# A change to a kernel

A Trainium2 kernel in raw Bass. Each change is traced through the code before it is run; then its result is given, and at the end why.

## The inputs

From the reference program:

~~~python
D_MODEL = 1024
BATCH = 1
SEQ = 512
DEPTH = 1
HEAD_DIM = 64
DIFF_WIDTH = D_MODEL // 2
NSA_WIDTH = D_MODEL - DIFF_WIDTH
DIFF_HEADS = DIFF_WIDTH // (2 * HEAD_DIM)
DIFF_V_DIM = 2 * HEAD_DIM
NSA_HEADS = NSA_WIDTH // HEAD_DIM
NSA_KV_HEADS = 2
NSA_GROUP = NSA_HEADS // NSA_KV_HEADS
CMP_BLOCK = 32
CMP_STRIDE = 16
CMP_HIDDEN = 2 * HEAD_DIM
SLC_BLOCK = 64
SLC_TOP = 16
WINDOW = 512
Q_BLOCK = 128
N_GROUPS = 8
EXPERTS_PER_GROUP = 8
N_EXPERTS = N_GROUPS * EXPERTS_PER_GROUP
TOP_K = 2
D_EXPERT = D_MODEL // 2
MOE_BLOCK = 128
NEG = -1e30
FORCE_BONUS = 1e4
EPS = 1e-6
IN_SPLITS = (DIFF_HEADS * 2 * HEAD_DIM, DIFF_HEADS * 2 * HEAD_DIM, DIFF_HEADS * DIFF_V_DIM,
             NSA_HEADS * HEAD_DIM) + (NSA_KV_HEADS * HEAD_DIM,) * 6 + (3 * NSA_HEADS,)
IN_COLS = sum(IN_SPLITS)
kernel_name = 'hymba_diffattn_nsa_hiermoe_block'
_drawn_inputs = setup_inputs
def setup_inputs(seed: int = 0) -> dict:
    key = jax.random.key(seed)
    ks = jax.random.split(key, 32)
    f32 = jnp.float32
    L, D = DEPTH, D_MODEL
    def nrm(k, shape, scale):
        return jax.random.normal(k, shape, f32) * scale
    return {
        'x': nrm(ks[0], (BATCH, SEQ, D), 1.0),
        'c': nrm(ks[1], (BATCH, D), 1.0),
        'w_ada': nrm(ks[2], (L, D, 6 * D), 0.5 * D ** -0.5),
        'b_ada': nrm(ks[3], (L, 6 * D), 0.02),
        'g_pre_mix': 1.0 + nrm(ks[4], (L, D), 0.05),
        'g_post_mix': 1.0 + nrm(ks[5], (L, D), 0.05),
        'g_pre_ffn': 1.0 + nrm(ks[6], (L, D), 0.05),
        'g_post_ffn': 1.0 + nrm(ks[7], (L, D), 0.05),
        'w_in': nrm(ks[8], (L, D, IN_COLS), D ** -0.5),
        'lam_q1': nrm(ks[9], (L, HEAD_DIM), 0.1),
        'lam_k1': nrm(ks[10], (L, HEAD_DIM), 0.1),
        'lam_q2': nrm(ks[11], (L, HEAD_DIM), 0.1),
        'lam_k2': nrm(ks[12], (L, HEAD_DIM), 0.1),
        'g_subln': 1.0 + nrm(ks[13], (L, DIFF_V_DIM), 0.05),
        'cmp_pos_k': nrm(ks[14], (L, CMP_BLOCK, HEAD_DIM), 0.1),
        'cmp_pos_v': nrm(ks[15], (L, CMP_BLOCK, HEAD_DIM), 0.1),
        'cmp_w1_k': nrm(ks[16], (L, CMP_BLOCK * HEAD_DIM, CMP_HIDDEN), (CMP_BLOCK * HEAD_DIM) ** -0.5),
        'cmp_w1_v': nrm(ks[17], (L, CMP_BLOCK * HEAD_DIM, CMP_HIDDEN), (CMP_BLOCK * HEAD_DIM) ** -0.5),
        'cmp_w2_k': nrm(ks[18], (L, CMP_HIDDEN, HEAD_DIM), CMP_HIDDEN ** -0.5),
        'cmp_w2_v': nrm(ks[19], (L, CMP_HIDDEN, HEAD_DIM), CMP_HIDDEN ** -0.5),
        'w_out': nrm(ks[20], (L, D, D), D ** -0.5),
        'w_router_grp': nrm(ks[21], (L, D, N_GROUPS), D ** -0.5),
        'b_router_grp': nrm(ks[22], (L, N_GROUPS), 0.01),
        'w_router_exp': nrm(ks[23], (L, D, N_EXPERTS), D ** -0.5),
        'b_router_exp': nrm(ks[24], (L, N_EXPERTS), 0.01),
        'w_exp_gate': nrm(ks[25], (L, N_EXPERTS, D, D_EXPERT), D ** -0.5),
        'w_exp_up': nrm(ks[26], (L, N_EXPERTS, D, D_EXPERT), D ** -0.5),
        'w_exp_down': nrm(ks[27], (L, N_EXPERTS, D_EXPERT, D), D_EXPERT ** -0.5),
    }
def setup_inputs(seed=0):
    import zlib
    import numpy as np
    out = dict(_drawn_inputs(seed))
    spreads = {}
    factors = {'g_post_ffn': 4.106,
     'lam_q1': 6.487,
     'lam_k1': 4.659,
     'cmp_pos_k': 8.0,
     'b_router_exp': 2.929}
    for name, (base, spread) in spreads.items():
        noise = np.random.default_rng([zlib.crc32(name.encode()), seed]).standard_normal(out[name].shape)
        drawn = base * np.exp(spread * noise) if base else spread * noise
        out[name] = jnp.asarray(drawn.astype(out[name].dtype))
    for name, factor in factors.items():
        out[name] = (out[name] * factor).astype(out[name].dtype)
    return out
~~~

## The kernel

This version passes the check below. Parts that the changes do not touch are left out, as marked.

~~~python
from contextlib import ExitStack
import concourse.bass as bass
from concourse import mybir
F32 = mybir.dt.float32
I32 = mybir.dt.int32
ALU = mybir.AluOpType
ACT = mybir.ActivationFunctionType
AX = mybir.AxisListType.X
P = 128
D = 1024
SEQ = 512
DC = D // P
NT = SEQ // P
HD = 64
NJ = 4
NSA_HEADS = 8
NCMP = 31
NCP = 32
CMP_BLOCK = 32
CMP_STRIDE = 16
NEG = -1e30
MAX_FLOOR = -1e20
SUM_FLOOR = 1e-30
EPS = 1e-6
LAMBDA_INIT = 0.8 - 0.6
SCALE = HD ** -0.5
NG = 8
NE = 64
NR = NG + NE
F = 512
CAP = 64
MAX_EXTRA = 2 * SEQ // (CAP + 1)
NCOL = NE + MAX_EXTRA + 1
NCMPR = SEQ // CAP - 1
NO_ROW = 1 << 14
C_DQ, C_DK, C_DV, C_NQ, C_KV = 0, 512, 1024, 1536, 2048
N_KV = 792
LEN = [P * (i + 1) for i in range(NT)]
QOFF = [P * i * (i + 1) // 2 for i in range(NT)]
TLEN = [SEQ - P * k for k in range(NT)]
TOFF = [sum(TLEN[:k]) for k in range(NT)]
NS = sum(LEN)
STEP_USES = (("A0", NT), ("A1", NT), ("NQ", 1), ("DV", 1), ("CMP", 1), ("S0", NT), ("S1", NT), ("DQ", 1),
             ("W0", NT), ("SUB", 1), ("W1", NT), ("DK", 1), ("ADA0", 1), ("ADA1", 1))
def first_uses(last):
    at, u = {}, 0
    for name, uses in STEP_USES:
        if not (last and name in ("DQ", "DK", "ADA0", "ADA1")):
            at[name] = u
            u += uses
    return at, u
USE, USES = first_uses(False)
LAST_USE, LAST_USES = first_uses(True)
PRE_USES = 20
ALL_USES = PRE_USES + (NJ - 1) * USES + LAST_USES
PRE_PROJ = 14
NBANK = 4
PRE_T = 10
T_USES = 22
N_SMALL = 13
N_CONST = 15
V_LOOP = 40
AHEAD = 1
OVF = 400
def build(nc, x, c, w_ada, b_ada, g_pre_mix, g_post_mix, g_pre_ffn, g_post_ffn, w_in,
# ... lines 66 to 68 left out
    with ExitStack() as ctx:
        def sb(name, shape, dt=F32):
            return ctx.enter_context(nc.sbuf_tensor(name, shape, dt))
        def sem(name):
            return ctx.enter_context(nc.semaphore(name))
# ... lines 74 to 79 left out
        qdn = sb("qdn", [P, 4, SEQ])
# ... lines 81 to 94 left out
        ones = sb("ones", [P, P])
# ... lines 96 to 115 left out
        kslc = sb("kslc", [P, SEQ])
# ... lines 117 to 157 left out
        addr_f = small[:, 376:384]
# ... lines 159 to 162 left out
        sidx = sb("sidx", [P, NCOL], I32)
# ... lines 164 to 170 left out
        def h2_chunk(t, c_):
            return ov[:, c_, t * P:(t + 1) * P]
# ... lines 173 to 176 left out
        sel2 = modsf[:, 2048:2560].rearrange("p (k t n) -> p k t n", k=2, t=NT)
        sel1 = [modsf[:, 2560 + b * 256:2816 + b * 256].rearrange("p (t n) -> p t n", t=NT) for b in range(2)]
# ... lines 179 to 185 left out
        eg = qn[:, 0, 64:96].rearrange("p (t e) -> p t e", t=NT)
        oh = [qn[:, 1, 0:256].rearrange("p (t e) -> p t e", t=NT),
              qn[:, 1, 256:512].rearrange("p (t e) -> p t e", t=NT)]
        lem = kd[:, 0:256].rearrange("p (t e) -> p t e", t=NT)
        sel = vd[:, :, :].rearrange("p t n -> p (t n)")[:, 0:256].rearrange("p (t e) -> p t e", t=NT)
        msum = vd[:, :, :].rearrange("p t n -> p (t n)")[:, 256:512].rearrange("p (t e) -> p t e", t=NT)
        rank = kslc[:, 0:256].rearrange("p (t e) -> p t e", t=NT)
        csum = kslc[:, 256:512].rearrange("p (t e) -> p t e", t=NT)
        cum = kwin[:, 64:128]
        iota_e = kwin[:, 128:192]
        key64 = kwin[:, 192:256]
        base_e = kwin[:, 256:320]
        slot_addr = kwin[:, 320:320 + CAP]
        rank8, base8, blk8 = kwin[:, 384:392], kwin[:, 392:400], kwin[:, 400:408]
        e8 = kwin[:, 408:416].rearrange("p (k t) -> p k t", k=2)
        over8 = kwin[:, 416:416 + 8 * NCMPR].rearrange("p (c m) -> p c m", m=NCMPR)
        oh2 = qn[:, 1, 0:512].rearrange("p (k t e) -> p k t e", k=2, t=NT)
        thr7 = kwin[:, 472:472 + NCMPR]
        kr = kwin[0:1, 480:480 + MAX_EXTRA + 1]
        pick = modsf[:, 0:512].rearrange("p (k t e) -> p k t e", k=2, t=NT)
        cmpx = modsf[:, 1024:2048]
        tri = dist[:, 0:P]
        ps = ctx.enter_context(nc.psum_tensor("ps", [P, 8, 512], F32))
        SB, TB, OD, ON = 0, 4, 6, 7
        y_d = nc.dram_tensor("y_d", (2 * 2 * SEQ, D // 2), F32, kind="Internal").ap()
        list_d = nc.dram_tensor("list_d", (CAP * NCOL, 1), I32, kind="Internal").ap()
# ... lines 212 to 218 left out
        v_step, v_loop, p_step = sem("v_step"), sem("v_loop"), sem("p_step")
# ... lines 220 to 236 left out
        eg_in, eg_out, e2_in, e2_out, m_ready, rank_full = (
            sem("eg_in"), sem("eg_out"), sem("e2_in"), sem("e2_out"), sem("m_ready"), sem("rank_full"))
        lists_empty, lists_zeroed, lists_stored, lists_loaded, addr_ready, idx_ready, over_ready = (
            sem("lists_empty"), sem("lists_zeroed"), sem("lists_stored"), sem("lists_loaded"),
            sem("addr_ready"), sem("idx_ready"), sem("over_ready"))
        sel_ready, v_moe = sem("sel_ready"), sem("v_moe")
        y_out = [sem("y_out0"), sem("y_out1")]
        idx_cp, xg_full, xg_ready, xT_full, xT_ready, gu_done, sg_ready, hid_ready, hT_full, hidT_ready, d_done, y_ready = (
            sem("idx_cp"), sem("xg_full"), sem("xg_ready"), sem("xT_full"), sem("xT_ready"), sem("gu_done"),
            sem("sg_ready"), sem("hid_ready"), sem("hT_full"), sem("hidT_ready"), sem("d_done"), sem("y_ready"))
# ... lines 247 to 261 left out
        def xn(t):
            return ovf[:, t * D:(t + 1) * D]
        def one(ap):
            return ap.rearrange("a p n -> (a p) n")
        def load_gu(eng, e, room):
            eng.dma_start(gu_rooms[room][:, 0:4096], one(wg_v[bass.ds(e, 1)])).then_inc(d_gu[room], 16)
            eng.dma_start(gu_rooms[room][:, 4096:8192], one(wu_v[bass.ds(e, 1)])).then_inc(d_gu[room], 16)
        def load_wd(eng, e, room):
            for half in range(2):
                eng.dma_start(dn_rooms[room][:, half * 2048:(half + 1) * 2048],
                              one(wd_v[bass.ds(e * 2 + half, 1)])).then_inc(d_wd[room], 16)
        def load_dqk(eng, j):
            for i, o in enumerate((C_DQ, C_DK)):
                eng.dma_start(w_slot[:, :, i * P:(i + 1) * P], w_in_v[:, :, bass.ds(j * P + o, P)]).then_inc(d_win, 16)
        def load_nv(eng, j):
            eng.dma_start(w_slot[:, :, 256:384], w_in_v[:, :, bass.ds(j * P + C_DV, P)]).then_inc(d_nv, 16)
            for hd in range(2):
                eng.dma_start(w_slot[:, :, 384 + hd * HD:448 + hd * HD],
                              w_in_v[:, :, bass.ds(j * HD + (C_NQ + hd * 256), HD)]).then_inc(d_nv, 16)
        def bank_wait(eng, j, u):
            eng.wait_ge(bank_free, j * USES + (PRE_USES + u - NBANK + 1))
        MAPS = [(0, "A0", 0), (0, "A1", 1), (1, "S0", 2), (2, "S1", 0), (1, "W0", 1), (2, "W1", 2)]
        M_A0, M_A1, M_S0, M_S1, M_W0, M_W1 = range(6)
        T_A, T_S0, T_S1, T_W0, T_C, T_W1 = range(6)
        T_FIRST = [0, 4, 8, 12, 16, 18]
        PRE_V = 2
        block = ctx.enter_context(nc.Block())
        @block.sync
        def _(sp):
# ... lines 291 to 303 left out
            def load_ada(h, half, used):
                sp.wait_ge(adacc_ready, used + AHEAD)
                sp.dma_start(ada_slot, w_ada_v[:, :, bass.ds(h * 512 + (2 * D + half * 512), 512)]).then_inc(d_ada, 16)
# ... lines 307 to 328 left out
            for i, v in enumerate((b_ada[0:1, 2 * D:3 * D], b_ada[0:1, 3 * D:4 * D], b_ada[0:1, 4 * D:5 * D],
                                   b_ada[0:1, 5 * D:6 * D], g_post_mix, g_pre_ffn, g_post_ffn)):
                sp.dma_start(bc_rows[:, i, :], v.to_broadcast([P, D])).then_inc(d_bc, 16)
            sp.wait_ge(mods_ready, 4)
            load_gu(sp, 1, 1)
# ... lines 334 to 336 left out
            load_wd(sp, 1, 1)
            sp.wait_ge(rank_full, 2)
            load_wd(sp, 2, 2)
            sp.wait_ge(lists_stored, 2 * NT * 16)
            lv = list_d.rearrange("(s n) a -> s (n a)", n=NCOL)
            sp.dma_start(sidx[0:CAP, :], lv).then_inc(lists_loaded, 16)
            sp.dma_start(sidx[CAP:P, :], lv).then_inc(lists_loaded, 16)
            def weights_after(e, room, used):
                sp.wait_ge(gu_done, used)
                load_gu(sp, e, room)
                sp.wait_ge(d_done, used)
                load_wd(sp, e, room)
            for e in range(3, 8):
                weights_after(e, e % 3 if e < 6 else e % 2, e - 2)
            with sp.Fori(0, (NE - 8) // 2) as g:
                for i in range(2):
                    weights_after(g * 2 + (8 + i), i, g * 2 + (7 + i))
            sp.wait_ge(over_ready, 2)
            n_blocks = sp.value_load(n_over[0:1, 0:1], min_val=0, max_val=MAX_EXTRA)
            def load_again(k, used):
                sp.wait_ge(over_ready, 2)
                e = sp.value_load(over_e[0:1, bass.ds(k, 1)], min_val=0, max_val=NE - 1)
                sp.wait_ge(gu_done, used)
                load_gu(sp, e, 0)
                sp.wait_ge(d_done, used)
                load_wd(sp, e, 0)
            with sp.If(n_blocks > 0):
                load_again(0, NE - 1)
            with sp.Fori(1, MAX_EXTRA) as k:
                with sp.If(k < n_blocks):
                    load_again(k, k + NE)
            sp.wait_ge(y_out[1], 16 * (NE // 2))
# ... lines 369 to 379 left out
        def _(pool):
            steps = [0]
            def step(ins):
                steps[0] += 1
                ins.then_inc(p_step, 1)
                pool.wait_ge(p_step, steps[0])
            small_loads = [(gsub, g_subln.rearrange("a p -> p a")),
                           (pos_in[:, 0, :], cmp_pos_k[0].rearrange("(b r) d -> b (r d)", r=2)),
# ... lines 388 to 396 left out
            pool.affine_select(out=ident[:, :], in_=ident[:, :], compare_op=ALU.not_equal, fill=1.0, base=0,
                               pattern=[[-1, P]], channel_multiplier=1).then_inc(k_ident, 1)
            pool.memset(ones[:, :], 1.0).then_inc(k_ident, 1)
            pool.memset(qdn[:, :, :], 0.0).then_inc(k_zero, 1)
            pool.memset(kcp[:, :], 0.0).then_inc(k_zero, 1)
# ... lines 402 to 420 left out
            steps[0] += 1
            pool.memset(sidx[0:CAP, :], NO_ROW).then_inc(lists_empty, 1)
            pool.wait_ge(lists_empty, 1)
            pool.dma_start(list_d.rearrange("(s n) a -> s (n a)", n=NCOL), sidx[0:CAP, :]).then_inc(lists_zeroed, 16)
            pool.wait_ge(on_free, NJ + AHEAD)
            pool.wait_ge(od_free, NJ + AHEAD)
# ... lines 427 to 429 left out
            pool.iota(iota_e, pattern=[[1, NE]], base=0, channel_multiplier=0,
                      allow_small_or_imprecise_dtypes=True).then_inc(k_router, 1)
            pool.iota(key64, pattern=[[-1, NE]], base=NE, channel_multiplier=0,
                      allow_small_or_imprecise_dtypes=True).then_inc(k_router, 1)
            pool.iota(key8, pattern=[[-1, NG]], base=NG, channel_multiplier=0,
                      allow_small_or_imprecise_dtypes=True).then_inc(k_router, 1)
            pool.iota(thr7, pattern=[[CAP, NCMPR]], base=CAP, channel_multiplier=0,
                      allow_small_or_imprecise_dtypes=True).then_inc(k_router, 1)
            pool.iota(kr, pattern=[[1, MAX_EXTRA + 1]], base=0, channel_multiplier=0,
                      allow_small_or_imprecise_dtypes=True).then_inc(k_router, 1)
            pool.iota(slot_addr, pattern=[[NCOL, CAP]], base=0, channel_multiplier=0,
                      allow_small_or_imprecise_dtypes=True).then_inc(k_router, 1)
            pool.wait_ge(addr_ready, 1)
            pool.wait_ge(lists_zeroed, 16)
            for i in range(2 * NT):
                pool.indirect_dma_start(list_d, bass.IndirectOffsetOnAxis(addr_i[:, i:i + 1], 0), val_i[:, i:i + 1], None,
                                        bounds_check=CAP * NCOL - 1, oob_is_err=False).then_inc(lists_stored, 16)
            scatter_max = pool.to_reg(4 * SEQ - 1)
            def scatter_rows(column, b, copied, copies, full):
                pool.tensor_copy(scol[:, b:b + 1], sidx[:, column]).then_inc(copied, 1)
                pool.wait_ge(copied, copies)
                pool.sem_inc(copy_seen, 1)
                pool.indirect_dma_start(y_d, bass.IndirectOffsetOnAxis(scol[:, b:b + 1], 0), yb[b], None,
                                        bounds_check=scatter_max, oob_is_err=False).then_inc(full, 16)
            pool.wait_ge(idx_ready, 2)
            for b in range(2):
                pool.wait_ge(y_ready, b + 1)
# ... lines 457 to 466 left out
            def overflow_rows(k):
                pool.wait_ge(y_ready, k + (NE + 1))
                pool.wait_ge(y_out[0], k * 16 + 16 * (NE // 2))
                scatter_rows(bass.ds(k + NE, 1), 0, idx_cp, k + (NE + 1), y_out[0])
                pool.wait_ge(over_ready, 2)
# ... lines 472 to 481 left out
        def _(pe):
            def mm(out_, lhsT, rhs, start=True, stop=True):
                return pe.matmul(out_, lhsT, rhs, start=start, stop=stop, skip_group_check=True)
            lo, hi = slice(0, HD), slice(HD, P)
            pe.wait_ge(k_ident, 2)
            def ada_columns(i):
                pe.wait_ge(acc_ready, i + 1)
                for c_ in range(DC):
                    ins = mm(ps[i % 2 * HD:(i % 2 + 1) * HD, SB + i // 2, c_:c_ + 1], ada_acc[:, i % 2, c_::DC], ones[:, 0:1])
                ins.then_inc(bank_full, 1)
# ... lines 492 to 528 left out
            def project(name, u):
                if name == "DV":
                    for t in range(NT):
                        for c_ in range(DC):
                            ins = mm(ps[:, SB + u % NBANK, t * P:(t + 1) * P], hT[:, c_, t * P:(t + 1) * P],
                                     w_slot[:, c_, 256:384], c_ == 0, c_ == DC - 1)
                else:
                    o = {"DQ": 0, "DK": 128, "NQ": 384}[name]
                    for c_ in range(DC):
                        ins = mm(ps[:, SB + u % NBANK, :], w_slot[:, c_, o:o + P], hT[:, c_, :], c_ == 0, c_ == DC - 1)
                ins.then_inc(bank_full, 1)
# ... lines 540 to 559 left out
            def head_step(j, last):
                at = LAST_USE if last else USE
                def bank(u):
                    return SB + u % NBANK
                def scores(m, q, k):
                    u = at[MAPS[m][1]]
                    for i in range(NT):
                        bank_wait(pe, j, u + i)
                        mm(ps[:, bank(u + i), 0:LEN[i]], q[:, i * P:(i + 1) * P], k[:, 0:LEN[i]]).then_inc(bank_full, 1)
                def heads(name):
                    bank_wait(pe, j, at[name])
                    project(name, at[name])
                def turn(unit, buf, k_tiles):
                    pe.wait_ge(p_ready, j * 6 + (unit + 1))
                    for k in k_tiles:
                        pe.wait_ge(tbank_free, j * T_USES + (PRE_T + T_FIRST[unit] + k - 1))
                        for i in range(k, NT):
                            ins = pe.transpose(ps[:, TB + k % 2, (i - k) * P:(i - k + 1) * P],
                                               prob[:, buf, QOFF[i] + k * P:QOFF[i] + (k + 1) * P], ident[:, :])
                        ins.then_inc(tbank_full, 1)
                def values(unit, bank_, rows, v, first):
                    for k in range(NT):
                        pe.wait_ge(tbank_free, j * T_USES + (PRE_T + T_FIRST[unit] + k + 1))
                        ins = mm(ps[rows, bank_, k * P:SEQ], v(k), probT[:, unit % 2, TOFF[k]:TOFF[k] + TLEN[k]],
                                 first and k == 0, k == NT - 1)
                    ins.then_inc(values_done, 1)
# ... lines 586 to 614 left out
                bank_wait(pe, j, at["SUB"])
                mm(ps[:, bank(at["SUB"]), :], ones[:, :], sqv).then_inc(bank_full, 1)
                turn(T_S1, 0, (0, 1))
                scores(M_W1, qn[:, 1, :], kwin)
# ... lines 619 to 622 left out
                def ada_row(half):
                    if not last:
                        u = at["ADA0"] + half
                        pe.wait_ge(adacc_ready, j * 2 + (half + 3 + AHEAD))
                        bank_wait(pe, j, u)
                        mm(ps[:, bank(u), :], ones[:, :], ada_acc[:, half, :]).then_inc(bank_full, 1)
                turn(T_W0, 1, (0, 1))
                ada_row(0)
# ... lines 631 to 653 left out
            def mixer(t, halves=(0, 1)):
                for n in halves:
                    for c_ in range(DC):
                        ins = mm(ps[:, 2 * t + n, :], ov[:, c_, t * P:(t + 1) * P], wo[:, c_, n * 512:(n + 1) * 512],
                                 c_ == 0, c_ == DC - 1)
                if halves[-1] == 1:
                    ins.then_inc(mix_full, 1)
            def turn_h2(t):
                pe.wait_ge(h2_ready, t + 1)
                for c_ in range(DC):
                    ins = pe.transpose(ps[:, 2 * t + c_ // 4, (c_ % 4) * P:(c_ % 4 + 1) * P], h2_chunk(t, c_), ident[:, :])
                ins.then_inc(h2T_full, 1)
            def logits(t):
                pe.wait_ge(h2T_ready, t + 1)
                for c_ in range(DC):
                    ins = mm(ps[:, 2 * t, 0:NR], h2T[t % 2][:, c_, :], w_r[:, c_, :], c_ == 0, c_ == DC - 1)
                ins.then_inc(rout_full, 1)
# ... lines 671 to 677 left out
            turn_h2(NT - 2)
            logits(NT - 2)
            turn_h2(NT - 1)
            logits(NT - 1)
            pe.wait_ge(m_ready, 1)
            pe.wait_ge(k_router, 7)
            msumf = msum.rearrange("p t e -> p (t e)")
            mm(ps[:, 1, 0:NT * NE], ones[:, :], msumf).then_inc(rank_full, 1)
            mm(ps[:, 0, 0:NT * NE], tri, msumf).then_inc(rank_full, 1)
            def gather(b):
                for t in range(NT):
                    for h, rows in enumerate((lo, hi)):
                        ins = mm(ps[rows, 0, :].rearrange("p (c q) -> p c q", c=4), sel1[b][:, t, :],
                                 ov[:, 4 * h:4 * h + 4, t * P:(t + 1) * P], t == 0, t == NT - 1)
                ins.then_inc(xg_full, 1)
            def turn_rows():
                for i in range(4):
                    ins = pe.transpose(ps[:, 1, i * P:(i + 1) * P], xg[:, i * P:(i + 1) * P], ident[:, :])
                ins.then_inc(xT_full, 1)
            def gate_up(b, room, done):
                for c_ in range(DC):
                    for h, rows in enumerate((lo, hi)):
                        ins = mm(ps[rows, 2 + b, :].rearrange("p (g n) -> p g n", g=2), xT[b][:, c_ % 4 * P + c_ // 4 * CAP:c_ % 4 * P + (c_ // 4 + 1) * CAP],
                                 gu_w[room][:, :, c_, h * 256:(h + 1) * 256], c_ == 0, c_ == DC - 1)
                ins.then_inc(done, 1)
            def turn_hidden(b, done):
                for jj in range(2):
                    ins = pe.transpose(ps[:, 4 + b, jj * P:(jj + 1) * P], hid[b][:, jj::2], ident[:, :])
                ins.then_inc(done, 1)
            def down(b, room, done):
                for i in range(4):
                    hf, jj = i // 2, i % 2
                    for n, rows in enumerate((lo, hi)):
                        ins = mm(ps[rows, 6 + b, :], hidT[b][:, jj * P + hf * CAP:jj * P + (hf + 1) * CAP],
                                 dn_w[room][:, hf, jj, n * 512:(n + 1) * 512], i == 0, i == 3)
                ins.then_inc(done, 1)
            def expert(e, b, room, use, following, down_first=False):
                def gather_next():
                    pe.wait_ge(sel_ready, e + 2)
                    gather(following)
                def turn_next():
                    pe.wait_ge(xg_ready, e + 2)
                    turn_rows()
                pe.wait_ge(xT_ready, e + 1)
                pe.wait_ge(d_gu[room], use * 32 + 32)
                gate_up(b, room, gu_done)
                if not down_first:
                    gather_next()
                pe.wait_ge(hid_ready, e + 1)
                turn_hidden(b, hT_full)
                if not down_first:
                    turn_next()
                pe.wait_ge(hidT_ready, e + 1)
                pe.wait_ge(d_wd[room], use * 32 + 32)
                down(b, room, d_done)
                if down_first:
                    gather_next()
                    turn_next()
            pe.wait_ge(sel_ready, 1)
            gather(0)
            pe.wait_ge(xg_ready, 1)
            turn_rows()
            for e in range(6):
                expert(e, e % 2, e % 3, e // 3, 1 - e % 2)
            with pe.Fori(0, (NE - 6) // 2) as g:
                for b in range(2):
                    expert(g * 2 + (6 + b), b, b, g + 2, 1 - b)
            pe.wait_ge(over_ready, 2)
            n_blocks = pe.value_load(n_over[0:1, 0:1], min_val=0, max_val=MAX_EXTRA)
            def overflow_block(k):
                pe.wait_ge(y_ready, k + NE)
                expert(k + NE, 0, 0, k + (NE // 2 - 1), 0, down_first=True)
                pe.wait_ge(over_ready, 2)
            with pe.If(n_blocks > 0):
                overflow_block(0)
            with pe.If(n_blocks > 1):
                with pe.Fori(1, MAX_EXTRA) as k:
                    with pe.If(k < n_blocks):
                        overflow_block(k)
        @block.scalar
        def _(act):
            act.sem_inc(on_free, AHEAD)
            def cols(v):
                return v.rearrange("a (p n) -> (a p) n", p=P)
# ... lines 762 to 795 left out
                def exps(m):
                    act.wait_ge(neg_ready, j * 6 + (m + 1))
                    for i in range(NT):
                        p_ = prob[:, MAPS[m][2], QOFF[i]:QOFF[i] + LEN[i]]
                        ins = act.activation(p_, p_, ACT.Exp, bias=nmx[:, m, i:i + 1], accum_out=lsum[:, m, i:i + 1])
                    ins.then_inc(exp_done, 1)
                def take(unit, k_tiles=range(NT)):
                    act.wait_ge(values_done, j * 6 + (PRE_V + unit - 1))
                    for k in k_tiles:
                        act.wait_ge(tbank_full, j * T_USES + (PRE_T + T_FIRST[unit] + k + 1))
                        act.activation(probT[:, unit % 2, TOFF[k]:TOFF[k] + TLEN[k]], ps[:, TB + k % 2, 0:TLEN[k]],
                                       ACT.Copy).then_inc(tbank_free, 1)
# ... lines 808 to 839 left out
            def take_h2T(t):
                act.wait_ge(h2T_full, t + 1)
                if t >= 2:
                    act.wait_ge(rout_full, t - 1)
                act.activation(h2T[t % 2], ps[:, 2 * t:2 * t + 2, :].rearrange("p a (c n) -> p (a c) n", c=4),
                               ACT.Copy).then_inc(h2T_ready, 1)
            def root_mean(out_, sums):
                return act.activation(out_, sums, ACT.Sqrt, scale=1.0 / D, bias=epsc)
            act.wait_ge(k_const, N_CONST)
# ... lines 849 to 866 left out
            def take_rows(e, b):
                act.wait_ge(xg_full, e + 1)
                act.activation(xg, ps[:, 0, :], ACT.Copy).then_inc(xg_ready, 1)
                act.wait_ge(xT_full, e + 1)
                act.activation(xT[b], ps[:, 1, :], ACT.Copy).then_inc(xT_ready, 1)
            def expert(e, b, following, buffer_free, down_first=False):
                act.wait_ge(gu_done, e + 1)
                act.activation(sg[b], ps[:, 2 + b, 0:256], ACT.Silu).then_inc(sg_ready, 1)
                if not down_first:
                    take_rows(e + 1, following)
                act.wait_ge(d_done, e + 1)
                if buffer_free is not None:
                    act.wait_ge(y_out[b], buffer_free)
                act.activation(yb[b], ps[:, 6 + b, :], ACT.Copy).then_inc(y_ready, 1)
                if down_first:
                    take_rows(e + 1, following)
            take_rows(0, 0)
            for b in range(2):
                expert(b, b, 1 - b, None)
            with act.Fori(1, NE // 2) as g:
                for b in range(2):
                    expert(g * 2 + b, b, 1 - b, g * 16)
            act.wait_ge(over_ready, 2)
            n_blocks = act.value_load(n_over[0:1, 0:1], min_val=0, max_val=MAX_EXTRA)
            def overflow_block(k):
                expert(k + NE, 0, 0, k * 16 + 16 * (NE // 2), down_first=True)
# ... lines 893 to 898 left out
            def root(t):
                act.wait_ge(f_ready, t + 1)
                act.activation(fsqj, ytok[t][:, 0:D], ACT.Square, accum_out=ssq3[:, t:t + 1]).then_inc(fsq, 1)
                act.wait_ge(fsq, t + 1)
                root_mean(rstd3[:, t:t + 1], ssq3[:, t:t + 1]).then_inc(frt, 1)
# ... lines 904 to 913 left out
        def _(dve):
# ... lines 915 to 917 left out
            def step(ins):
                steps[0] += 1
                ins.then_inc(v_step, 1)
                dve.wait_ge(v_step, steps[0])
            def mean_square(ap, n):
                return dve.tensor_scalar(ap, ap, 1.0 / n, EPS, ALU.mult, ALU.add)
# ... lines 924 to 927 left out
            def weigh(buf, w, advance, last):
                advance(dve.tensor_scalar(ada_acc[:, buf, :], w[:, 0, :], cs[:, 0:1], None, ALU.mult))
                for c_ in range(1, DC):
                    ins = dve.scalar_tensor_tensor(ada_acc[:, buf, :], w[:, c_, :], cs[:, c_:c_ + 1],
                                                   ada_acc[:, buf, :], ALU.mult, ALU.add)
                    if c_ < DC - 1:
                        advance(ins)
                ins.then_inc(last, 1)
# ... lines 936 to 990 left out
            def drain(name, u):
                src = ps[:, SB + u % NBANK, :]
                if name in ("DQ", "NQ"):
                    q, (c0, c1) = (qd, (0, 0)) if name == "DQ" else (qn, (1, 2))
                    dve.tensor_scalar(q[0:HD, 0, :], src[0:HD], qsc[0:HD, c0:c0 + 1], None, ALU.mult)
                    ins = dve.tensor_scalar(q[HD:P, 1, :], src[HD:P], qsc[HD:P, c1:c1 + 1], None, ALU.mult)
                elif name == "DK":
                    ins = dve.tensor_copy(kd[:, :], src)
                else:
                    ins = dve.tensor_copy(vd[:, :, :].rearrange("p t n -> p (t n)"), src)
                ins.then_inc(bank_free, 1)
# ... lines 1002 to 1013 left out
            def head_step(j, last):
                at = LAST_USE if last else USE
                n = [0]
                def lstep(ins):
                    n[0] += 1
                    ins.then_inc(v_loop, 1)
                    dve.wait_ge(v_loop, j * V_LOOP + n[0])
                def full(u):
                    dve.wait_ge(bank_full, j * USES + (PRE_USES + u + 1))
                def self_read(u):
                    dve.wait_ge(bank_free, j * USES + (PRE_USES + u + 1))
                def bank(u):
                    return SB + u % NBANK
                def heads(name):
                    full(at[name])
                    drain(name, at[name])
                def biased(m, buf_free):
                    col_, name, buf = MAPS[m]
                    u = at[name]
                    dve.wait_ge(tbank_full, j * T_USES + (PRE_T + buf_free))
                    for i in range(NT):
                        full(u + i)
                        dve.sem_inc(scores_seen, 1)
                        dve.tensor_tensor_reduce(prob[:, buf, QOFF[i]:QOFF[i] + LEN[i]], ps[:, bank(u + i), 0:LEN[i]],
                                                 dist[:, SEQ - LEN[i]:SEQ], slope[:, col_:col_ + 1], -3.0e38, ALU.add,
                                                 ALU.max, mx[:, m, i:i + 1]).then_inc(bank_free, 1)
                    self_read(u + NT - 1)
                    dve.tensor_scalar(nmx[:, m, :], mx[:, m, :], -1.0, None, ALU.mult).then_inc(neg_ready, 1)
                def weighted(m, g_):
                    buf = MAPS[m][2]
                    dve.wait_ge(exp_done, j * 6 + (m + 1))
                    lstep(dve.tensor_scalar(rl[:, m, :], lsum[:, m, :], SUM_FLOOR, None, ALU.max))
                    lstep(dve.reciprocal(rl[:, m, :], rl[:, m, :]))
                    lstep(dve.tensor_tensor(rl[:, m, :], rl[:, m, :], g_, ALU.mult))
                    for i in range(NT):
                        p_ = prob[:, buf, QOFF[i]:QOFF[i] + LEN[i]]
                        ins = dve.tensor_scalar(p_, p_, rl[:, m, i:i + 1], None, ALU.mult)
                    ins.then_inc(p_ready, 1)
# ... lines 1052 to 1081 left out
                lstep(dve.tensor_scalar(cmx, cmx, MAX_FLOOR, None, ALU.max))
                dve.tensor_tensor(pc8, pc8, cmx.unsqueeze(2).to_broadcast([P, 8, NCP]), ALU.subtract).then_inc(cmp_sub, 1)
                biased(M_S0, 0)
                biased(M_S1, T_FIRST[T_A] + NT)
# ... lines 1086 to 1100 left out
                lstep(dve.tensor_tensor(clv, clv, gcur[:, :, 0, :], ALU.mult))
                dve.tensor_tensor(pc8, pc8, cl.unsqueeze(2).to_broadcast([P, 8, NCP]), ALU.mult).then_inc(p_ready, 1)
                weighted(M_W1, gcur[:, 1, 2, :])
                def ada_row(half):
                    full(at["ADA0"] + half)
                    dve.tensor_copy(modsf[:, bass.ds(j * D + (D + half * 512), 512)],
                                    ps[:, bank(at["ADA0"] + half), :]).then_inc(bank_free, 1)
# ... lines 1108 to 1152 left out
            def wide(ap, shape):
                return ap.unsqueeze(2).to_broadcast(shape)
            def first_max(onehot, vals, mval, keyrow, shape, kk_):
                step(dve.tensor_tensor(onehot, vals, wide(mval, shape), ALU.is_equal))
                step(dve.tensor_tensor(onehot, onehot, keyrow.unsqueeze(1).to_broadcast(shape), ALU.mult))
                step(dve.tensor_reduce(kk_, onehot, AX, ALU.max))
                step(dve.tensor_tensor(onehot, onehot, wide(kk_, shape), ALU.is_equal))
            step(dve.tensor_reduce(mg, lg[:, :, 0:NG], AX, ALU.max))
            dve.tensor_tensor(eg, lg[:, :, 0:NG], wide(mg, b8), ALU.subtract).then_inc(eg_in, 1)
            first_max(ohg, lg[:, :, 0:NG], mg, key8, b8, rt[:, 1, :])
            b88 = [P, NT, NG, NE // NG]
# ... lines 1164 to 1172 left out
            first_max(oh[1], lem, v2, key64, b64, rt[:, 6, :])
            dve.tensor_tensor(msum, oh[0], oh[1], ALU.add).then_inc(m_ready, 1)
            dve.tensor_tensor(e2, v2, v1, ALU.subtract).then_inc(e2_in, 1)
            dve.wait_ge(eg_out, 1)
            step(dve.tensor_reduce(pgrp, eg, AX, ALU.add))
            dve.wait_ge(e2_out, 1)
            step(dve.tensor_scalar(mg, e2, 1.0, None, ALU.add))
            step(dve.tensor_tensor(mg, mg, pgrp, ALU.mult))
            step(dve.reciprocal(wts[:, :, 0], mg))
            step(dve.tensor_tensor(wts[:, :, 1], wts[:, :, 0], e2, ALU.mult))
            step(dve.tensor_scalar(e8, rt[:, 5:7, :], -1.0, float(NE), ALU.mult, ALU.add))
            dve.wait_ge(rank_full, 1)
            step(dve.tensor_copy(csum, ps[:, 1, 0:NT * NE].rearrange("p (t e) -> p t e", t=NT)))
            for t in range(1, NT):
                step(dve.tensor_tensor(csum[:, t, :], csum[:, t, :], csum[:, t - 1, :], ALU.add))
            dve.wait_ge(rank_full, 2)
            ranks = ps[:, 0, 0:NT * NE].rearrange("p (t e) -> p t e", t=NT)
            dve.tensor_copy(rank[:, 0, :], ranks[:, 0, :]).then_inc(v_step, 1)
            steps[0] += 1
            step(dve.tensor_tensor(rank[:, 1:NT, :], ranks[:, 1:NT, :], csum[:, 0:NT - 1, :], ALU.add))
            cnt = csum[:, NT - 1, :]
            thr3 = thr7.unsqueeze(2).to_broadcast([P, NCMPR, NE])
            cmp3 = cmpx[:, 0:NCMPR * NE].rearrange("p (m e) -> p m e", m=NCMPR)
            step(dve.tensor_tensor(cmp3, cnt.unsqueeze(1).to_broadcast([P, NCMPR, NE]), thr3, ALU.is_gt))
            step(dve.tensor_reduce(extra_row, cmp3.rearrange("p m e -> p e m"), AX, ALU.add))
            step(dve.tensor_tensor_scan(cum, ones[:, 0:NE], extra_row, 0.0, ALU.mult, ALU.add))
            step(dve.tensor_tensor(base_e, cum, extra_row, ALU.subtract))
            b2 = [P, 2, NT, NE]
            def of_chosen(out_, table):
                step(dve.tensor_tensor(pick, oh2, table, ALU.mult))
                step(dve.tensor_reduce(out_.rearrange("p (k t) -> p k t", k=2), pick, AX, ALU.add))
            of_chosen(rank8, rank.unsqueeze(1).to_broadcast(b2))
            of_chosen(base8, base_e.unsqueeze(1).unsqueeze(1).to_broadcast(b2))
            step(dve.tensor_tensor(over8, rank8.unsqueeze(2).to_broadcast([P, 8, NCMPR]),
                                   thr7.unsqueeze(1).to_broadcast([P, 8, NCMPR]), ALU.is_ge))
            step(dve.tensor_reduce(blk8, over8, AX, ALU.add))
            e8f = e8.rearrange("p k t -> p (k t)")
            dve.scalar_tensor_tensor(rank8, blk8, -float(CAP), rank8, ALU.mult, ALU.add).then_inc(v_step, 1)
            steps[0] += 1
            step(dve.scalar_tensor_tensor(base8, base8, float(NE - 1), blk8, ALU.add, ALU.add))
            dve.tensor_scalar(blk8, blk8, 1.0, None, ALU.min).then_inc(v_step, 1)
            steps[0] += 1
            step(dve.tensor_tensor(base8, base8, e8f, ALU.subtract))
            step(dve.tensor_tensor(base8, base8, blk8, ALU.mult))
            step(dve.tensor_tensor(base8, base8, e8f, ALU.add))
            step(dve.scalar_tensor_tensor(addr_f, rank8, float(NCOL), base8, ALU.mult, ALU.add))
            dve.tensor_copy(addr_i[:, :], addr_f).then_inc(addr_ready, 1)
            def moved_on(ins, count):
                ins.then_inc(v_moe, 1)
                dve.wait_ge(v_moe, count)
            def next_one_hots(b, count, done):
                av = addr_f.rearrange("p (k t) -> p k t", k=2)
                moved_on(dve.tensor_tensor(sel2, av.unsqueeze(3).to_broadcast([P, 2, NT, CAP]),
                                           slot_addr.unsqueeze(1).unsqueeze(1).to_broadcast([P, 2, NT, CAP]),
                                           ALU.is_equal), count)
                dve.tensor_tensor(sel1[b], sel2[:, 0], sel2[:, 1], ALU.add).then_inc(done, 1)
                moved_on(dve.tensor_scalar(addr_f, addr_f, 1.0, None, ALU.subtract), count + 1)
            dve.wait_ge(addr_ready, 1)
            next_one_hots(0, 1, sel_ready)
            oe = cmpx[0:1, 0:(MAX_EXTRA + 1) * NE].rearrange("p (k e) -> p k e", e=NE)
            step(dve.tensor_tensor(oe, cum[0:1, :].unsqueeze(1).to_broadcast([1, MAX_EXTRA + 1, NE]),
                                   kr.unsqueeze(2).to_broadcast([1, MAX_EXTRA + 1, NE]), ALU.is_le))
            step(dve.tensor_reduce(small[0:1, OVF:OVF + MAX_EXTRA + 1], oe, AX, ALU.add))
            dve.tensor_scalar(over_e[0:1, :], small[0:1, OVF:OVF + MAX_EXTRA + 1], float(NE - 1), None, ALU.min).then_inc(over_ready, 1)
            dve.tensor_copy(n_over[0:1, 0:1], cum[0:1, NE - 1:NE]).then_inc(over_ready, 1)
            dve.wait_ge(lists_loaded, 32)
            dve.tensor_scalar(sidx[0:CAP, :], sidx[0:CAP, :], 2.0, None, ALU.mult).then_inc(idx_ready, 1)
            dve.tensor_scalar(sidx[CAP:P, :], sidx[CAP:P, :], 2.0, 1.0, ALU.mult, ALU.add).then_inc(idx_ready, 1)
            def expert(e, b, following):
                dve.wait_ge(xg_full, e + 1)
                next_one_hots(following, e * 2 + 3, sel_ready)
                dve.wait_ge(sg_ready, e + 1)
                dve.tensor_tensor(hid[b], sg[b], ps[:, 2 + b, 256:512], ALU.mult).then_inc(hid_ready, 1)
                dve.wait_ge(hT_full, e + 1)
                dve.tensor_copy(hidT[b], ps[:, 4 + b, 0:256]).then_inc(hidT_ready, 1)
            with dve.Fori(0, NE // 2) as g:
                for b in range(2):
                    expert(g * 2 + b, b, 1 - b)
            dve.wait_ge(over_ready, 2)
            n_blocks = dve.value_load(n_over[0:1, 0:1], min_val=0, max_val=MAX_EXTRA)
            def overflow_block(k):
                expert(k + NE, 0, 0)
# ... lines 1255 to 1260 left out
            def finish(t):
                dve.wait_ge(frt, t + 1)
                step(dve.reciprocal(rstd3[:, t:t + 1], rstd3[:, t:t + 1]))
                dve.wait_ge(f_scaled, t + 1)
                dve.scalar_tensor_tensor(xs[:, t, :], ytok[t][:, D:2 * D], rstd3[:, t:t + 1], xs[:, t, :], ALU.mult,
                                         ALU.add).then_inc(o_ready, 1)
# ... lines 1267 to 1275 left out
_INS = ['x', 'c', 'w_ada', 'b_ada', 'g_pre_mix', 'g_post_mix', 'g_pre_ffn', 'g_post_ffn', 'w_in',
# ... lines 1277 to 1279 left out
def kernel(**inputs):
# ... lines 1281 to 1286 left out
    for name in _INS:
        a = _np.ascontiguousarray(inputs[name])
        arrays[f"in_{name}_dram"] = a
        args.append(nc.dram_tensor(f"in_{name}_dram", a.shape, _mybir.dt.from_np(a.dtype), kind="ExternalInput").ap())
    args.append(nc.dram_tensor("out_dram", (1, SEQ, D), F32, kind="ExternalOutput").ap())
# ... lines 1292 to 1295 left out
~~~

## The check

Each version is built for the chip and then run in the instruction-level simulator with its race detector on. The run must end, and the outputs must be finite and agree with the reference within bounds. A version can fail by a data race, a semaphore race, a deadlock, NaN or inf, wrong values, a read of memory that it has not written, or a refusal by the build. The simulator fills memory that was never written with NaN and refuses most reads of bytes that still belong to an earlier tile. The race detector takes semaphore waits and drains, with what follows from them, as order. Queue order serves between TensorE's matmuls and transposes, except in the row-tile case below; on another engine it does not order a compute instruction's write after an earlier compute instruction's read, whatever the distance. It also counts as data races, when nothing orders them, two engines on one PSUM bank and 32-partition quadrant, reads included; two matmuls from different row tiles of one tiling mode into one bank and quadrant; and two Pool instructions in which different Q7 cores both read or both write the same 16 partitions, the cores being counted from each operand's start partition. A wait on an engine's compute instruction covers its earlier compute instructions. Most reads of SBUF or PSUM bytes last written under another tensor's name are refused, padding included.

## Change 1, to the kernel above

~~~diff
--- before.py
+++ after.py
@@ -189,8 +189,7 @@
         lem = kd[:, 0:256].rearrange("p (t e) -> p t e", t=NT)
         sel = vd[:, :, :].rearrange("p t n -> p (t n)")[:, 0:256].rearrange("p (t e) -> p t e", t=NT)
         msum = vd[:, :, :].rearrange("p t n -> p (t n)")[:, 256:512].rearrange("p (t e) -> p t e", t=NT)
-        rank = kslc[:, 0:256].rearrange("p (t e) -> p t e", t=NT)
-        csum = kslc[:, 256:512].rearrange("p (t e) -> p t e", t=NT)
+        cnt = kslc[:, 0:NE]
         cum = kwin[:, 64:128]
         iota_e = kwin[:, 128:192]
         key64 = kwin[:, 192:256]
@@ -346,20 +345,23 @@
                 load_gu(sp, e, room)
                 sp.wait_ge(d_done, used)
                 load_wd(sp, e, room)
-            for e in range(3, 8):
-                weights_after(e, e % 3 if e < 6 else e % 2, e - 2)
-            with sp.Fori(0, (NE - 8) // 2) as g:
+            for e in range(3, 9):
+                weights_after(e, e % 3, e - 2)
+            for e in (9, 10):
+                weights_after(e, (e + 1) % 2, e - 2)
+            with sp.Fori(0, (NE - 12) // 2) as g:
                 for i in range(2):
-                    weights_after(g * 2 + (8 + i), i, g * 2 + (7 + i))
+                    weights_after(g * 2 + (11 + i), i, g * 2 + (10 + i))
+            weights_after(NE - 1, 0, NE - 2)
             sp.wait_ge(over_ready, 2)
             n_blocks = sp.value_load(n_over[0:1, 0:1], min_val=0, max_val=MAX_EXTRA)
             def load_again(k, used):
                 sp.wait_ge(over_ready, 2)
                 e = sp.value_load(over_e[0:1, bass.ds(k, 1)], min_val=0, max_val=NE - 1)
                 sp.wait_ge(gu_done, used)
-                load_gu(sp, e, 0)
+                load_gu(sp, e, 1)
                 sp.wait_ge(d_done, used)
-                load_wd(sp, e, 0)
+                load_wd(sp, e, 1)
             with sp.If(n_blocks > 0):
                 load_again(0, NE - 1)
             with sp.Fori(1, MAX_EXTRA) as k:
@@ -681,9 +683,14 @@
             logits(NT - 1)
             pe.wait_ge(m_ready, 1)
             pe.wait_ge(k_router, 7)
-            msumf = msum.rearrange("p t e -> p (t e)")
-            mm(ps[:, 1, 0:NT * NE], ones[:, :], msumf).then_inc(rank_full, 1)
-            mm(ps[:, 0, 0:NT * NE], tri, msumf).then_inc(rank_full, 1)
+            for t in range(NT):
+                for s in range(t):
+                    mm(ps[:, 0, t * NE:(t + 1) * NE], ones[:, :], msum[:, s, :], s == 0, False)
+                ins = mm(ps[:, 0, t * NE:(t + 1) * NE], tri, msum[:, t, :], t == 0, True)
+            ins.then_inc(rank_full, 1)
+            for t in range(NT):
+                ins = mm(ps[:, 1, 0:NE], ones[:, :], msum[:, t, :], t == 0, t == NT - 1)
+            ins.then_inc(rank_full, 1)
             def gather(b):
                 for t in range(NT):
                     for h, rows in enumerate((lo, hi)):
@@ -737,16 +744,17 @@
             gather(0)
             pe.wait_ge(xg_ready, 1)
             turn_rows()
-            for e in range(6):
+            for e in range(9):
                 expert(e, e % 2, e % 3, e // 3, 1 - e % 2)
-            with pe.Fori(0, (NE - 6) // 2) as g:
-                for b in range(2):
-                    expert(g * 2 + (6 + b), b, b, g + 2, 1 - b)
+            with pe.Fori(0, (NE - 10) // 2) as g:
+                for i in range(2):
+                    expert(g * 2 + (9 + i), 1 - i, i, g + 3, i)
+            expert(NE - 1, 1, 0, NE // 2 - 2, 0)
             pe.wait_ge(over_ready, 2)
             n_blocks = pe.value_load(n_over[0:1, 0:1], min_val=0, max_val=MAX_EXTRA)
             def overflow_block(k):
                 pe.wait_ge(y_ready, k + NE)
-                expert(k + NE, 0, 0, k + (NE // 2 - 1), 0, down_first=True)
+                expert(k + NE, 0, 1, k + (NE // 2 - 2), 0, down_first=True)
                 pe.wait_ge(over_ready, 2)
             with pe.If(n_blocks > 0):
                 overflow_block(0)
@@ -880,6 +888,7 @@
                 act.activation(yb[b], ps[:, 6 + b, :], ACT.Copy).then_inc(y_ready, 1)
                 if down_first:
                     take_rows(e + 1, following)
+            act.wait_ge(addr_ready, 1)
             take_rows(0, 0)
             for b in range(2):
                 expert(b, b, 1 - b, None)
@@ -1181,32 +1190,38 @@
             step(dve.reciprocal(wts[:, :, 0], mg))
             step(dve.tensor_tensor(wts[:, :, 1], wts[:, :, 0], e2, ALU.mult))
             step(dve.tensor_scalar(e8, rt[:, 5:7, :], -1.0, float(NE), ALU.mult, ALU.add))
+            b2 = [P, 2, NT, NE]
+            def of_chosen(out_, table):
+                step(dve.tensor_tensor(pick, oh2, table, ALU.mult))
+                step(dve.tensor_reduce(out_.rearrange("p (k t) -> p k t", k=2), pick, AX, ALU.add))
+            def one_hots(b, count, done):
+                av = addr_f.rearrange("p (k t) -> p k t", k=2)
+                moved_on(dve.tensor_tensor(sel2, av.unsqueeze(3).to_broadcast([P, 2, NT, CAP]),
+                                           slot_addr.unsqueeze(1).unsqueeze(1).to_broadcast([P, 2, NT, CAP]),
+                                           ALU.is_equal), count)
+                dve.tensor_tensor(sel1[b], sel2[:, 0], sel2[:, 1], ALU.add).then_inc(done, 1)
+            def moved_on(ins, count):
+                ins.then_inc(v_moe, 1)
+                dve.wait_ge(v_moe, count)
+            def next_column(count):
+                moved_on(dve.tensor_scalar(addr_f, addr_f, 1.0, None, ALU.subtract), count)
             dve.wait_ge(rank_full, 1)
-            step(dve.tensor_copy(csum, ps[:, 1, 0:NT * NE].rearrange("p (t e) -> p t e", t=NT)))
-            for t in range(1, NT):
-                step(dve.tensor_tensor(csum[:, t, :], csum[:, t, :], csum[:, t - 1, :], ALU.add))
+            of_chosen(rank8, ps[:, 0, 0:NT * NE].rearrange("p (t e) -> p t e", t=NT).unsqueeze(1).to_broadcast(b2))
+            e8f = e8.rearrange("p k t -> p (k t)")
+            step(dve.scalar_tensor_tensor(addr_f, rank8, float(NCOL), e8f, ALU.mult, ALU.add))
+            one_hots(0, 1, sel_ready)
             dve.wait_ge(rank_full, 2)
-            ranks = ps[:, 0, 0:NT * NE].rearrange("p (t e) -> p t e", t=NT)
-            dve.tensor_copy(rank[:, 0, :], ranks[:, 0, :]).then_inc(v_step, 1)
-            steps[0] += 1
-            step(dve.tensor_tensor(rank[:, 1:NT, :], ranks[:, 1:NT, :], csum[:, 0:NT - 1, :], ALU.add))
-            cnt = csum[:, NT - 1, :]
+            step(dve.tensor_copy(cnt, ps[:, 1, 0:NE]))
             thr3 = thr7.unsqueeze(2).to_broadcast([P, NCMPR, NE])
             cmp3 = cmpx[:, 0:NCMPR * NE].rearrange("p (m e) -> p m e", m=NCMPR)
             step(dve.tensor_tensor(cmp3, cnt.unsqueeze(1).to_broadcast([P, NCMPR, NE]), thr3, ALU.is_gt))
             step(dve.tensor_reduce(extra_row, cmp3.rearrange("p m e -> p e m"), AX, ALU.add))
             step(dve.tensor_tensor_scan(cum, ones[:, 0:NE], extra_row, 0.0, ALU.mult, ALU.add))
             step(dve.tensor_tensor(base_e, cum, extra_row, ALU.subtract))
-            b2 = [P, 2, NT, NE]
-            def of_chosen(out_, table):
-                step(dve.tensor_tensor(pick, oh2, table, ALU.mult))
-                step(dve.tensor_reduce(out_.rearrange("p (k t) -> p k t", k=2), pick, AX, ALU.add))
-            of_chosen(rank8, rank.unsqueeze(1).to_broadcast(b2))
             of_chosen(base8, base_e.unsqueeze(1).unsqueeze(1).to_broadcast(b2))
             step(dve.tensor_tensor(over8, rank8.unsqueeze(2).to_broadcast([P, 8, NCMPR]),
                                    thr7.unsqueeze(1).to_broadcast([P, 8, NCMPR]), ALU.is_ge))
             step(dve.tensor_reduce(blk8, over8, AX, ALU.add))
-            e8f = e8.rearrange("p k t -> p (k t)")
             dve.scalar_tensor_tensor(rank8, blk8, -float(CAP), rank8, ALU.mult, ALU.add).then_inc(v_step, 1)
             steps[0] += 1
             step(dve.scalar_tensor_tensor(base8, base8, float(NE - 1), blk8, ALU.add, ALU.add))
@@ -1217,35 +1232,28 @@
             step(dve.tensor_tensor(base8, base8, e8f, ALU.add))
             step(dve.scalar_tensor_tensor(addr_f, rank8, float(NCOL), base8, ALU.mult, ALU.add))
             dve.tensor_copy(addr_i[:, :], addr_f).then_inc(addr_ready, 1)
-            def moved_on(ins, count):
-                ins.then_inc(v_moe, 1)
-                dve.wait_ge(v_moe, count)
-            def next_one_hots(b, count, done):
-                av = addr_f.rearrange("p (k t) -> p k t", k=2)
-                moved_on(dve.tensor_tensor(sel2, av.unsqueeze(3).to_broadcast([P, 2, NT, CAP]),
-                                           slot_addr.unsqueeze(1).unsqueeze(1).to_broadcast([P, 2, NT, CAP]),
-                                           ALU.is_equal), count)
-                dve.tensor_tensor(sel1[b], sel2[:, 0], sel2[:, 1], ALU.add).then_inc(done, 1)
-                moved_on(dve.tensor_scalar(addr_f, addr_f, 1.0, None, ALU.subtract), count + 1)
             dve.wait_ge(addr_ready, 1)
-            next_one_hots(0, 1, sel_ready)
+            next_column(2)
             oe = cmpx[0:1, 0:(MAX_EXTRA + 1) * NE].rearrange("p (k e) -> p k e", e=NE)
             step(dve.tensor_tensor(oe, cum[0:1, :].unsqueeze(1).to_broadcast([1, MAX_EXTRA + 1, NE]),
                                    kr.unsqueeze(2).to_broadcast([1, MAX_EXTRA + 1, NE]), ALU.is_le))
             step(dve.tensor_reduce(small[0:1, OVF:OVF + MAX_EXTRA + 1], oe, AX, ALU.add))
             dve.tensor_scalar(over_e[0:1, :], small[0:1, OVF:OVF + MAX_EXTRA + 1], float(NE - 1), None, ALU.min).then_inc(over_ready, 1)
             dve.tensor_copy(n_over[0:1, 0:1], cum[0:1, NE - 1:NE]).then_inc(over_ready, 1)
-            dve.wait_ge(lists_loaded, 32)
-            dve.tensor_scalar(sidx[0:CAP, :], sidx[0:CAP, :], 2.0, None, ALU.mult).then_inc(idx_ready, 1)
-            dve.tensor_scalar(sidx[CAP:P, :], sidx[CAP:P, :], 2.0, 1.0, ALU.mult, ALU.add).then_inc(idx_ready, 1)
             def expert(e, b, following):
                 dve.wait_ge(xg_full, e + 1)
-                next_one_hots(following, e * 2 + 3, sel_ready)
+                one_hots(following, e * 2 + 3, sel_ready)
+                next_column(e * 2 + 4)
                 dve.wait_ge(sg_ready, e + 1)
                 dve.tensor_tensor(hid[b], sg[b], ps[:, 2 + b, 256:512], ALU.mult).then_inc(hid_ready, 1)
                 dve.wait_ge(hT_full, e + 1)
                 dve.tensor_copy(hidT[b], ps[:, 4 + b, 0:256]).then_inc(hidT_ready, 1)
-            with dve.Fori(0, NE // 2) as g:
+            expert(0, 0, 1)
+            dve.wait_ge(lists_loaded, 32)
+            dve.tensor_scalar(sidx[0:CAP, :], sidx[0:CAP, :], 2.0, None, ALU.mult).then_inc(idx_ready, 1)
+            dve.tensor_scalar(sidx[CAP:P, :], sidx[CAP:P, :], 2.0, 1.0, ALU.mult, ALU.add).then_inc(idx_ready, 1)
+            expert(1, 1, 0)
+            with dve.Fori(1, NE // 2) as g:
                 for b in range(2):
                     expert(g * 2 + b, b, 1 - b)
             dve.wait_ge(over_ready, 2)
~~~

### Trace

1. Hunks in order.
 - SBUF views: `rank` and `csum` go; `cnt = kslc[:, 0:NE]` comes.
 - SP: static loads cover e = 3..10, the loop covers 11..62, then 63. Overflow moves to room 1 (`d_gu`, `d_wd`, `gu_done`, `d_done`).
 - PE ranks: bank 0 holds full running ranks, bank 1 columns 0:64 hold totals (`rank_full`).
 - PE experts: nine static, a loop of 27 pairs, then 63. Overflow uses room 1.
 - ACT: waits on `addr_ready` before `take_rows(0, 0)`.
 - DVE: rank lookup straight from PSUM, an early `addr_f` and `one_hots(0, 1, sel_ready)`, `cnt` copied afterwards.
 - DVE tail: `next_column(2)`; experts 0 and 1 are peeled, with the `sidx` scaling between them; the loop starts at 1.

2. Is any needed value lost with `rank` and `csum`? `cnt` is written by `step(dve.tensor_copy(cnt, ps[:, 1, 0:NE]))` and read next through `cnt.unsqueeze(1)`, after the step's wait. No printed line still names the other two. They fell inside the old `kslc` range, so `cnt` takes no new bytes.

3. Load schedule, room by room. e = 3..8 use `e % 3`.
 - Room 0 has users 0, 3, 6, then 9, 11, ..., 63.
 - Room 1 has 1, 4, 7, then 10, 12, ..., 62.
 - Room 2 has 2, 5, 8.

 Is each room free at its reload? e = 8 waits for `gu_done` 6, which is expert 5 finished. e = 9 waits for 7, expert 6. e = 10 waits for 8, expert 7. Loop g = 0: e = 11 in room 0 waits for 10, expert 9; e = 12 in room 1 waits for 11, expert 10. g = 13: e = 37, room 0, waits for 36, expert 35. Last, g = 25: e = 61 waits for 60, e = 62 waits for 61. Then 63 waits for 62, expert 61. The `d_done` waits use the same numbers for the down weights.

4. PE against this. In the static part `use = e // 3` gives 0, 1, 2 for each room. Loop g = 0: `expert(9, 1, 0, 3, 0)` and `expert(10, 0, 1, 3, 1)`, the fourth use of each room, waiting for 3*32+32 = 128. g = 13: e = 35, room 0, use 16; room 0's uses before it are 3 plus 13 (9..33). g = 26: e = 61, 62 with use 29. The final call has use 64/2-2 = 30; room 0 has 3 + 28 = 31 uses, last index 30. Buffer b equals e parity throughout: 9 has 1, 62 has 0, 63 has 1. `following` is always the other buffer.

5. Overflow. Room 1 has 3 + 27 = 30 ordinary uses, so block k is use 30 + k, as `k + (NE // 2 - 2)` says. `load_again(0, 63)` waits until experts 0..62 are done, and 62 is room 1's last user. For k = 1 the wait is 65, which is block 64 done. Could two loads in flight mix on one `d_gu`? Each reload waits for a matmul of the room's previous user, and PE waited for that load's full 32 before it; the counts stay separate.

6. Does something else take room 2's bytes before expert 8 ends? The room definitions are left out. The printed code after the ordinary experts waits on `y_out[1]` at 512, long after expert 8. Nothing printed writes that room earlier.

7. Bank 0 rank matmuls. t = 0: `tri` with start True. t = 1: ones x msum0 with start True, then `tri` x msum1 adding. t = 3: s = 0 starts, s = 1, 2 add, `tri` adds. Does the start at t = 1 destroy columns 0:64? The Trainium skill's PSUM page says `first_mm` clears the bits over the bank and not the data. Groups are opened one after another and none resumes after a later start, so all sums stand. The result is `tri` x msum[t] plus totals of earlier tiles, which is what the old `csum[t-1]` addition gave. Bank 1 starts at t = 0 and adds three more, the same total as the old `csum[NT-1]`. Sums are small integers.

8. PSUM conflicts. After `rank_full` 1 DVE reads bank 0 while PE writes bank 1: different banks. `gather(0)` writes bank 0 only after `sel_ready` 1, which follows the stepped `pick` multiply. `turn_rows` writes bank 1; could it meet DVE's read of `ps[:, 1, 0:NE]`? That read is stepped before `addr_ready`; ACT waits `addr_ready` before `take_rows(0, 0)`, whose `xg_ready` PE awaits before `turn_rows`. The new ACT wait closes this.

9. New DVE operands. `ps[:, 0, 0:256]` viewed as [P, 2, NT, NE] with a zero step has the same rank as the removed SBUF operand. It is the only PSUM input beside `oh2`, and `pick` is FP32 in SBUF. `scalar_tensor_tensor(addr_f, rank8, ...)` reads `rank8` and `e8`, both stepped. `slot_addr` comes from Pool; PE waits `k_router` 7 before the first rank matmul, and `rank_full` 1 follows.

10. Early one-hots. Column 0 needs addresses slot*80. A token with e = 0 and rank r < 64 gets 80r in both versions. With rank 64 or more, the early address is at least 5120, while the largest slot address is 63*80 = 5040, so it matches none. Others have residue 1..63 modulo 80. The old version sent overflow rows to columns 64 and above, never column 0. `sel1[0]` is therefore equal. NCOL = 64+15+1 = 80.

11. Is early `sel1[0]` (modsf 2560:2816) overwritten while `gather(0)` reads it? Between there, DVE writes `pick` 0:512 and `cmpx` inside 1024:2048. `extra_row`'s place is left out; the printed views do not put it there. The later final `addr_f` write follows the `moved_on(..., 1)` wait, so the earlier read is over. `v_moe` runs 1, 2, then 3 and 4 for e = 0, 5 and 6 for e = 1, 7 at e = 2, and 129 and 130 at e = 63.

12. Does peeling expert 0 before `lists_loaded` deadlock? DVE needs `xg_full` 1, `sg_ready` 1, `hT_full` 1. PE reaches `turn_hidden` through `sel_ready` 2, given by that same DVE body, and `hid_ready` 1. SP needs only `rank_full` 2 and `lists_stored` 128, from Pool after `addr_ready`. ACT's expert 2 waits for `y_out[0]` 16, which needs `idx_ready` 2, issued before DVE's expert 1. Expert 1 needs `xg_full` 2, `sg_ready` 2 and `hT_full` 2, all reachable without `y_out`. No cycle.

13. What did the old `lists_loaded` wait also order? It kept `hid[0]`, `hidT[0]` and, through them, `yb[0]` behind Pool's scatters. These buffers' places are left out; the printed scatter sources are `addr_i` and `val_i`, and `sidx` is its own tensor, still guarded by `lists_loaded` 32. No printed overlap.

14. Weighing. The riskiest new access is the bank 1 read of totals against `turn_rows`, closed by `act.wait_ge(addr_ready, 1)`. Room and use counts agree to the last trip, values match, and no wait cycle exists. What remains open is aliasing of unseen buffers with room 2, `sel1` or `hid`. The forecast is that the version passes.

Verdict before the run: it passes the check (chance of passing: 84 in 100).

### Result

The version passed the check.

## Why change 1 passed

A near version failed with a data race:

~~~text
RaceCondition: Single-core race (core 0)
WRITE(qdn) without proper synchronization with prior op READ(qdn) which is DVE instruction #682, but this WRITE is only synchronized with DVE instructions through #676.
Prior Instruction I-3912 : DVE TensorTensor wait:S[v_step]>=102 out=[dt.float32@mods_set:[[4096, 128], [1, 512]]] in=[dt.float32@qdn_set+1536:[[2048, 128], [1, 512]], dt.float32@kwin_set+256:[[512, 128], [0, 2], [0, 4], [1, 64]]] op=AluOpType.mult  update:S[v_step]++1
[cut]
~~~

From that version to this one:

~~~diff
--- before.py
+++ after.py
@@ -889,4 +889,5 @@
                 if down_first:
                     take_rows(e + 1, following)
+            act.wait_ge(addr_ready, 1)
             take_rows(0, 0)
             for b in range(2):
~~~

The risk comes from releasing `sel_ready` early. `one_hots(0, 1, sel_ready)` lets PE run `gather(0)`, and `xg_full` then lets ACT write `xg` and later `xT[0]`, while DVE still needs `oh2` for `base8`.

The near version lacks `act.wait_ge(addr_ready, 1)`, and its message fits this. The prior read takes `qdn` at 1536, which is `qn[:, 1, ...]`, and `kwin` at 256, which is `base_e`, so it is the `pick` multiply in `of_chosen(base8, ...)`, #682. Counting back over `base_e`, the scan, the reduce, the `is_gt` and the `cnt` copy gives #676, the add that increments `sel_ready`. The write is therefore ordered only after that add. The message does not name the writer; ACT's copy into `xg` or `xT[0]` is likely, as their definitions are left out.

With the added line, ACT starts `take_rows(0, 0)` only after the `addr_i` copy, and a wait on it covers every earlier DVE instruction. That rule comes from the check's text. The old code gave `sel_ready` only after `dve.wait_ge(addr_ready, 1)`, so the same reads were safe there. The line also keeps `turn_rows` off bank 1 until `cnt` is copied; no run isolates that conflict.

On a chip. No chip run of this version is shown, and a pass in the simulator leaves that open.

The trace in hindsight. The forecast was right. Step 8 decided it by picking out the ACT wait, but for only one of its duties: bank 1. The reported race is on the SBUF bytes of `oh2`, which no step tested against ACT's first writes. Recounting confirms NCOL 80, room 1's 30 ordinary uses, `v_moe` 130 at e = 63 and `lists_stored` 128. Step 14 ranks "the bank 1 read of totals" first and its open list omits `xg` and `xT`. Steps 6, 11 and 13 rested on left-out placements (room 2, `extra_row`, `hid`); in the simulator the pass settles these doubts.

To carry over. When a change signals a consumer earlier in a producer's chain, list every buffer that the producer still reads afterwards, SBUF views as well as PSUM banks, and find the wait that holds each later writer of those bytes.
